# A change to a kernel

A Trainium2 kernel in raw Bass. Each change is traced through the code before it is run; then its result is given, and at the end why.

## The inputs

From the reference program:

~~~python
D_MODEL = 1024
BATCH = 1
SEQ = 1024
DEPTH = 1
N_MIXERS = 2
EPS = 1e-6
ATT_Q_HEADS = 16
ATT_KV_HEADS = 4
ATT_GROUP = ATT_Q_HEADS // ATT_KV_HEADS
ATT_HEAD_DIM = 64
WINDOW = 128
ATT_BLOCK = 128
REL_BUCKETS = 32
REL_MAX_DIST = 128
RET_HEADS = 4
RET_QK_DIM = D_MODEL // RET_HEADS
RET_V_DIM = 2 * RET_QK_DIM
RET_CHUNK = 128
ROPE_BASE = 10000.0
FFN_HIDDEN = -(-8 * D_MODEL // (3 * 256)) * 256
CHUNK = 64
N_MOD = 6
M_HEADS = 4
M_QK_DIM = 128
M_V_DIM = 256
M_QK_WIDTH = M_HEADS * M_QK_DIM
M_V_WIDTH = M_HEADS * M_V_DIM
CONV_WIDTH = 4
A_HEADS = 8
Q_LORA = 384
KV_LORA = 256
QK_NOPE = 128
QK_ROPE = 64
V_HEAD = 128
A_V_WIDTH = A_HEADS * V_HEAD
ROPE_THETA = 10000.0
Q_BLOCK = 128
N_BRANCHES = 2
IN_SIZES = (M_QK_WIDTH, M_QK_WIDTH, M_V_WIDTH, M_V_WIDTH, M_HEADS, M_HEADS,
            Q_LORA, KV_LORA, QK_ROPE, N_BRANCHES * D_MODEL)
D_IN = sum(IN_SIZES)
IN_SPLIT_POINTS = tuple(sum(IN_SIZES[:i + 1]) for i in range(len(IN_SIZES) - 1))
N_GROUPS = 4
def setup_inputs(seed=0):
    out = dict(first_inputs(seed))
    for name, value in second_inputs(seed + 1).items():
        if name != "x":
            out[name + "_2"] = value
    return out
def setup_inputs(seed=0):
    import zlib
    import numpy as np
    out = dict(_drawn_inputs(seed))
    spreads = {}
    factors = {'att_sink': 64.0,
     'mix_norm_pre': 3.931,
     'mix_norm_post': 2.864,
     'ffn_norm_pre': 2.675,
     'ffn_norm_post': 3.423,
     'mod_b_2': 3.458,
     'norm1_g_2': 8.0,
     'conv_b_2': 8.0,
     'igate_b_2': 64.0,
     'fgate_b_2': 7.545,
     'q_norm_g_2': 8.0,
     'kv_norm_g_2': 8.0,
     'w_uq_2': 3.751,
     'norm2_g_2': 5.39,
     'b_group_2': 7.762,
     'b_router_2': 8.0,
     'final_norm_g_2': 7.517}
    for name, (base, spread) in spreads.items():
        noise = np.random.default_rng([zlib.crc32(name.encode()), seed]).standard_normal(out[name].shape)
        drawn = base * np.exp(spread * noise) if base else spread * noise
        out[name] = __import__('jax').numpy.asarray(drawn.astype(out[name].dtype))
    for name, factor in factors.items():
        out[name] = (out[name] * factor).astype(out[name].dtype)
    return out
~~~

## The kernel

This version passes the check below. Parts that the changes do not touch are left out, as marked.

~~~python
from contextlib import ExitStack
import numpy as np
import concourse.bass as bass
from concourse import mybir
F32 = mybir.dt.float32
F32R = mybir.dt.float32r
I32 = mybir.dt.int32
U32 = mybir.dt.uint32
ACT = mybir.ActivationFunctionType
ALU = mybir.AluOpType
AX = mybir.AxisListType
P = 128
D = 1024
KD = D // P
S = 1024
NB = S // P
HALF = 512
# ... lines 18 to 20 left out
KIB = 1024
BASE = 16512
X_AT = BASE
A_AT = X_AT + 32 * KIB
B_AT = A_AT + 64 * KIB
W_AT = B_AT + 64 * KIB
C_AT = W_AT + 24 * KIB
FREE_AT = C_AT + 4 * KIB
def ds(i, n=1):
    return bass.ds(i, n)
class Chip:
    def __init__(self, nc, ctx):
# ... lines 33 to 44 left out
    def sem(self, name):
        s = self.nc.alloc_semaphore(name=name)
        self.sems.append(s)
        return s
# ... lines 49 to 52 left out
    def weights(self, name, kw, raw_at=None):
        at = W_AT if raw_at else W_AT + 8 * kw
        raw = self.place(name + "_w_raw", [P, 2, kw], F32, raw_at or W_AT)
        hi = self.place(name + "_w_hi", [P, 2, kw], F32R, at)
        lo = self.place(name + "_w_lo", [P, 2, kw], F32R, at + 8 * kw)
# ... lines 58 to 63 left out
        def _(sp):
            sp.dma_start(chip.gains[:], gains_dram.rearrange("p (g k) -> p g k", k=KD)).then_inc(loaded, 16)
            sp.wait_ge(loaded, 16)
        @block.gpsimd
        def _(pool):
            nc.gpsimd.memset(chip.ones[:], 1.0).then_inc(made, 1)
            nc.gpsimd.memset(chip.ident[:], 0.0).then_inc(zeroed, 1)
            pool.wait_ge(zeroed, 1)
            nc.gpsimd.affine_select(out=chip.ident[:], in_=chip.ident[:], compare_op=ALU.not_equal,
                                    fill=1.0, base=0, pattern=[[-1, P]], channel_multiplier=1).then_inc(made, 1)
def modulation(chip, w_dram, bias_dram, cond_dram):
# ... lines 75 to 77 left out
    acc = chip.place("mod_acc", [P, 2, D], F32, W_AT)
# ... lines 79 to 85 left out
        def _(sp):
            sp.dma_start(cond[:], cond_dram).then_inc(small_in, 16)
            sp.dma_start(bias[:], bias_dram).then_inc(small_in, 16)
            for i in range(STEPS):
                if i >= 2:
                    sp.wait_ge(summed, KD * (i - 1))
                sp.dma_start(w[i % 2][:].rearrange("p k n -> p (k n)"), w_dram[i, :, :]).then_inc(w_in[i % 2], 16)
        @block.scalar
        def _(act):
            act.wait_ge(small_in, 32)
            nc.scalar.activation(act_c[:], cond[:], ACT.Silu).then_inc(silu_done, 1)
# ... lines 97 to 115 left out
        def _(pe):
            for i in range(STEPS):
                pe.wait_ge(summed, KD * (i + 1))
                for m in range(KD):
                    mm = nc.tensor.matmul(chip.psum[:, 0, KD * i + m:KD * i + m + 1], acc[:, i % 2, m * P:(m + 1) * P],
                                          chip.ones[:, 0:1], start=True, stop=True)
                mm.then_inc(turned, 1)
class LaterModulation:
    COLS, TILES, SPLIT = 384, 8, 5
    def __init__(self, chip, name, w_dram, cond_at, mod_at, places):
        self.chip, self.w_dram, self.cond_at, self.mod_at = chip, w_dram, cond_at, mod_at
        self.w = (chip.place(name + "_w0", [P, self.SPLIT, self.COLS], F32, places[0]),
                  chip.place(name + "_w1", [P, KD - self.SPLIT, self.COLS], F32, places[1]))
        self.acc = chip.place(name + "_acc", [P, self.COLS], F32, FREE_AT)
        self.w_in, self.summed, self.turned = (chip.sem(f"{name}_{x}") for x in ("w_in", "summed", "turned"))
    def on_sp(self, sp, t):
        sp.wait_ge(self.summed, KD * t + KD)
        cut = self.SPLIT * self.COLS
        for w, part in zip(self.w, (slice(0, cut), slice(cut, KD * self.COLS))):
            sp.dma_start(w[:].rearrange("p k n -> p (k n)"),
                         self.w_dram[ds(t), :, part].rearrange("s p n -> p (s n)")).then_inc(self.w_in, 16)
# ... lines 137 to 140 left out
    def on_dve(self, dve, t):
# ... lines 142 to 151 left out
    def on_pe(self, pe, t):
        pe.wait_ge(self.summed, KD * t + 2 * KD)
        n = self.COLS // P
        for m in range(n):
            mm = pe.matmul(self.chip.psum[:, 4, ds(n * t + m)], self.acc[:, m * P:(m + 1) * P], self.chip.ones[:, 0:1],
                           start=True, stop=True)
        mm.then_inc(self.turned, 1)
# ... lines 159 to 163 left out
def rstd_steps(chip, name, width, n, bank, summed, out):
# ... lines 165 to 167 left out
    def on_dve(dve):
        dve.wait_ge(summed, 1)
        nc.vector.tensor_scalar(out[:], sums, 1.0 / width, EPS, ALU.mult, ALU.add).then_inc(var, 1)
        dve.wait_ge(root, 1)
        nc.vector.reciprocal(out[:], out[:]).then_inc(done, 1)
        dve.wait_ge(done, 1)
    def on_act(act):
        act.wait_ge(var, 1)
        nc.scalar.activation(out[:], out[:], ACT.Sqrt).then_inc(root, 1)
    return on_dve, on_act
def norm_modulate(chip, name, xs, n_k, n, load_x=None, update=None, gain=None, scale_col=None, shift_col=None,
                  hi=None, lo=None, store_x=None, whole=None, beside=None):
# ... lines 180 to 188 left out
    x_in = [chip.sem(f"{name}_x_in{u}") for u in range(4)]
# ... lines 190 to 194 left out
    pairs = (n_k + 1) // 2
# ... lines 196 to 203 left out
    def make_lo(engine, k, sem):
        engine.wait_ge(q["hi"], k + 1)
        engine.tensor_tensor(lo[:, k, :], full(k), hi[:, k, :].bitcast(F32), ALU.subtract).then_inc(q[sem], 1)
    def free_ring(engine, k):
        if whole is None and k >= 4:
            engine.wait_ge(q["hi"], k - 3)
# ... lines 210 to 213 left out
    with nc.Block() as block:
        @block.sync
        def _(sp):
            if beside:
                beside[0](sp)
            if load_x is not None:
                for u in range(4):
                    sp.dma_start(xs[:, 2 * u:2 * u + 2, :], load_x[:, 2 * u:2 * u + 2, :]).then_inc(x_in[u], 16)
# ... lines 222 to 225 left out
        def _(pe):
# ... lines 227 to 234 left out
            for i in range(pairs):
                if 2 * i + 1 < n_k:
                    pe.wait_ge(q["paired"], i + 1)
                else:
                    pe.wait_ge(q["square"], n_k)
# ... lines 240 to 242 left out
                mm.then_inc(q["used"] if i < pairs - 1 else q["summed"], 1)
        @block.scalar
        def _(act):
# ... lines 246 to 249 left out
            for k in range(n_k):
                if load_x is not None:
                    act.wait_ge(x_in[k // 2], 16)
# ... lines 253 to 260 left out
            for k in range(n_k):
# ... lines 262 to 269 left out
                if whole is None:
                    full_made(act, k)
                    nc.scalar.copy(hi[:, k, :], full(k)).then_inc(q["hi"], 1)
# ... lines 273 to 284 left out
        def _(dve):
            if gain is not None:
# ... lines 287 to 289 left out
                else:
                    nc.vector.tensor_copy(coef[:, 0:n_k], gain).then_inc(q["coef"], 1)
# ... lines 292 to 314 left out
            for k in range(n_k + 3):
# ... lines 316 to 322 left out
                        free_ring(dve, k)
                        if scale_col is not None:
                            nc.vector.tensor_scalar(full(k), tt[k % 4][:], coef[:, k:k + 1],
                                                    chip.mod[:, shift_col + k:shift_col + k + 1], ALU.mult, ALU.add).then_inc(q["full_d"], 1)
                        else:
                            nc.vector.tensor_scalar(full(k), tt[k % 4][:], coef[:, k:k + 1], None, ALU.mult).then_inc(q["full_d"], 1)
# ... lines 329 to 335 stand in the diff
    n_kc = n_k // chunks
    w_raw, w_hi, w_lo = chip.weights(name, n_kc * P, raw_at)
    w_in = [chip.sem(f"{name}_w_in{u}") for u in range(2)]
    hi_made, lo_made, used = chip.sem(name + "_w_hi_made"), chip.sem(name + "_w_lo_made"), chip.sem(name + "_used")
    first_lo = chip.sem(name + "_first_lo")
    per = 2 * chunks
    def sums(u):
        return chip.psum[:, 2 * u:2 * u + nh, :].rearrange("p h t -> p (h t)")
    n_pairs = (n_m + 1) // 2
    tail = chunks * (n_m - 2 * (n_pairs - 1))
    def pairs(engine, body):
        if n_pairs > 1:
            with engine.Fori(0, n_pairs - 1) as j:
                body(j, False, per)
        body(n_pairs - 1, True, tail)
    def tiles(engine, j, steps, work):
        for u in range(steps // chunks):
            work(engine, j, u, sums(u), used, chunks * (2 * j + u + 1) + 2)
    with nc.Block() as block:
        @block.sync
        def _(sp):
            sp.sem_inc(hi_made, 2)
            sp.sem_inc(lo_made, 2)
            if "sp" in start:
                start["sp"](sp)
            def body(j, is_last, steps):
                for v in range(steps):
                    s = per * j + v
                    sp.wait_ge(hi_made, s + 1)
# ... lines 365 to 371 stand in the diff
        @block.scalar
        def _(act):
            def split(slot, s, arrived):
                act.wait_ge(w_in[slot], arrived)
# ... lines 376 to 381 stand in the diff
                for v in range(steps):
                    if not (is_last and v == steps - 1):
                        split((v + 1) % 2, per * j + v + 1, 16 * (chunks * j + (v + 1) // 2 + 1))
                    if on_act and v % chunks == chunks - 1:
                        u = v // chunks
                        on_act(act, j, u, sums(u), used, chunks * (2 * j + u + 1) + 2)
            pairs(act, body)
            if "act" in end:
                end["act"](act)
        @block.gpsimd
        def _(pool):
            if "pool" in start:
                start["pool"](pool)
            def body(j, is_last, steps, first=False):
                for v in range(steps):
                    if first and v == 0:
                        pool.wait_ge(first_lo, 1)
                        pool.sem_inc(lo_made, 1)
                        continue
                    pool.wait_ge(hi_made, per * j + v + 3)
                    nc.gpsimd.tensor_tensor(w_lo[:, v % 2, :], w_raw[:, v % 2, :], w_hi[:, v % 2, :].bitcast(F32),
                                            ALU.subtract).then_inc(lo_made, 1)
                    if on_pool and v % chunks == chunks - 1:
                        u = v // chunks
                        on_pool(pool, j, u, sums(u), used, chunks * (2 * j + u + 1) + 2)
            body(0, False, per, first=True)
            with pool.Fori(1, n_pairs - 1) as j:
                body(j, False, per)
            body(n_pairs - 1, True, tail)
            if "pool" in end:
                end["pool"](pool)
        @block.vector
# ... lines 414 to 419 stand in the diff
                pairs(dve, lambda j, is_last, steps: tiles(dve, j, steps, on_dve))
            if "dve" in end:
                end["dve"](dve)
        @block.tensor
        def _(pe):
# ... lines 425 to 431 stand in the diff
                    if c == 0:
# ... lines 433 to 438 stand in the diff
                                                      start=(c == 0 and k == 0 and p3 == 0),
                                                      stop=(c == chunks - 1 and k == n_kc - 1 and p3 == 2))
# ... lines 441 to 452 stand in the diff
    squared, added, copied, coef_made = (chip.sem(f"{name}_{x}") for x in ("squared", "added", "copied", "coef_made"))
    x_in = chip.sem(name + "_x_in")
    def start_sp(sp):
        if load_x is not None:
            sp.dma_start(chip.x[:], load_x).then_inc(x_in, 16)
    def start_pe(pe):
        if beside:
            beside.start_pe(pe)
    def end_dve(dve):
        if beside:
            beside.end_dve(nc.vector)
    def end_sp(sp):
        if load_x is not None:
            sp.wait_ge(x_in, 16)
# ... lines 467 to 470 left out
    def on_act(act, j, u, sums, used, done):
        act.wait_ge(used, done)
        act.wait_ge(added, 2 * j + u + 1)
        nc.scalar.activation(sq[u][:], sums, ACT.Square).then_inc(squared, 1)
        nc.scalar.activation(tile_of(y, 2 * j + u), sums, ACT.Identity, scale=coef[:, ds(2 * j + u)]).then_inc(copied, 1)
    def start_dve(dve):
        nc.vector.tensor_tensor(coef[:], chip.mod[:, gate_col:gate_col + KD], post_gain, ALU.mult).then_inc(coef_made, 1)
        dve.sem_inc(added, 1)
        nc.vector.memset(acc[:], 0.0).then_inc(added, 1)
        if beside:
            beside.start_dve(dve)
    def on_dve(dve, j, u, sums, used, done):
        if beside:
            beside.on_dve(nc.vector, 2 * j + u)
        dve.wait_ge(squared, 2 * j + u + 3)
# ... lines 486 to 494 stand in the diff
        nm = f"ff{half}"
        xs = chip.x[:, :, half * HALF:(half + 1) * HALF]
        h_hi = chip.place(nm + "_h_hi", [P, KD, HALF], F32R, A_AT)
        h_lo = chip.place(nm + "_h_lo", [P, KD, HALF], F32R, A_AT + 16 * KIB)
        g_hi = chip.place(nm + "_g_hi", [P, KF, HALF], F32R, A_AT + 32 * KIB)
        g_lo = chip.place(nm + "_g_lo", [P, KF, HALF], F32R, A_AT + 76 * KIB)
        y = chip.place(nm + "_y", [P, KD, HALF], F32, A_AT)
        acc = chip.place(nm + "_yacc", [P, HALF], F32, FREE_AT + 14 * KIB)
        silu = chip.place(nm + "_silu", [P, HALF], F32, FREE_AT)
        gated = chip.place(nm + "_gated", [P, HALF], F32, FREE_AT + 2 * KIB)
        norm_modulate(chip, nm + "n", xs, KD, HALF, gain=chip.gains[:, 2, :], scale_col=32, shift_col=24, hi=h_hi, lo=h_lo)
        silu_made, gated_made, hi_made, lo_made = (chip.sem(f"{nm}_{s}") for s in ("silu", "gated_", "g_hi_made", "g_lo_made"))
        def start_act(act):
            act.sem_inc(silu_made, 1)
        def on_act(act, j, u, sums, used, done):
            if u == 0:
                act.wait_ge(used, done)
                act.wait_ge(gated_made, j + 1)
                nc.scalar.activation(silu[:], sums, ACT.Silu).then_inc(silu_made, 1)
        def start_dve(dve):
            dve.sem_inc(gated_made, 1)
            dve.sem_inc(lo_made, 1)
        def on_dve(dve, j, u, sums, used, done):
            if u == 1:
                dve.wait_ge(used, done)
                dve.wait_ge(silu_made, j + 2)
                dve.wait_ge(lo_made, j + 1)
                nc.vector.tensor_tensor(gated[:], sums, silu[:], ALU.mult).then_inc(gated_made, 1)
                dve.wait_ge(gated_made, j + 2)
                nc.vector.tensor_copy(tile_of(g_hi, j), gated[:]).then_inc(hi_made, 1)
                dve.wait_ge(hi_made, j + 1)
                nc.vector.tensor_tensor(tile_of(g_lo, j), gated[:], tile_of(g_hi, j).bitcast(F32),
                                        ALU.subtract).then_inc(lo_made, 1)
        gemm(chip, nm + "i", w_in_dram, 2 * KF, KD, h_hi, h_lo, HALF,
             lambda pe, j, u: pe.wait_ge((silu_made, gated_made)[u], j + 1),
             on_act=on_act, on_dve=on_dve, start={"act": start_act, "dve": start_dve})
        project(chip, nm + "o", w_out_dram, KF, g_hi, g_lo, HALF, y, acc, chip.gains[:, 3, :], 40, chunks=2, raw_at=A_AT + 16 * KIB,
                beside=LaterModulation(chip, nm + "m", mod_w_dram[8 * half:8 * half + 8, :, :], KD, (6 + 3 * half) * KD,
# ... lines 533 to 538 left out
def band_bias(chip, rel_dram, onehot_dram, mask_dram, table_dram, bias):
# ... lines 540 to 547 left out
    def on_sp(sp):
        sp.dma_start(rel[:], rel_dram).then_inc(loaded, 16)
        sp.dma_start(onehot[:], onehot_dram).then_inc(loaded, 16)
        sp.dma_start(mask[:], mask_dram).then_inc(loaded, 16)
        sp.wait_ge(tabled, 1)
        sp.dma_start(table_dram, table[:]).then_inc(stored, 16)
        sp.wait_ge(stored, 16)
        src = bass.AP(tensor=table_dram.tensor, offset=0, ap=[[1, P], [HALF, AH], [1, BAND]])
        sp.dma_start(turned[:], src).then_inc(spread, 16)
    def on_pe(pe):
        pe.wait_ge(loaded, 48)
        nc.tensor.matmul(chip.psum[0:AH, 4, :], rel[:], onehot[:], start=True, stop=True).then_inc(product, 1)
    def on_dve(dve):
        dve.wait_ge(product, 1)
        nc.vector.scalar_tensor_tensor(table[:], chip.psum[0:AH, 4, :], 8.0, mask[:], ALU.mult, ALU.add).then_inc(tabled, 1)
        dve.wait_ge(spread, 16)
        nc.vector.tensor_copy(bias[:], turned[:, :, ::-1]).then_inc(made, 1)
    return on_sp, on_pe, on_dve
def token_major(chip, pe, a_hi, a_lo, w_hi, w_lo, n_k, width, before, summed, bank=0):
# ... lines 567 to 575 left out
def band_values(chip, wv_dram, h_hi, h_lo, v, bias_steps):
# ... lines 577 to 582 left out
    w_in, hi_made, lo_made, summed, copied = (chip.sem("bv_" + s) for s in ("w_in", "hi_made", "lo_made", "summed", "copied"))
    with nc.Block() as block:
        @block.sync
        def _(sp):
            sp.dma_start(raw[:], wv_dram).then_inc(w_in, 16)
            bias_sp(sp)
        @block.scalar
        def _(act):
            act.wait_ge(w_in, 16)
            nc.scalar.copy(w_hi[:], raw[:]).then_inc(hi_made, 1)
            for n in range(NB):
                act.wait_ge(summed, n + 1)
                nc.scalar.copy(v[:, n, :], chip.psum[:, n % 2, 0:W]).then_inc(copied, 1)
        @block.gpsimd
        def _(pool):
            pool.wait_ge(hi_made, 1)
            nc.gpsimd.tensor_tensor(w_lo[:], raw[:], w_hi[:].bitcast(F32), ALU.subtract).then_inc(lo_made, 1)
        @block.tensor
        def _(pe):
            bias_pe(pe)
            pe.wait_ge(lo_made, 1)
            token_major(chip, pe, h_hi, h_lo, w_hi, w_lo, KD, W,
                        lambda n: pe.wait_ge(copied, n - 1) if n >= 2 else None, summed)
        @block.vector
        def _(dve):
            bias_dve(dve)
def band_attention(chip, w_dram, sink_dram, h_hi, h_lo, bias, v, y):
# ... lines 610 to 636 left out
    def band(n):
        lo, hi = max(0, n - 1), min(NB, n + 2)
        return lo, hi - lo, (lo - (n - 1)) * P
    with nc.Block() as block:
        @block.sync
        def _(sp):
            sp.dma_start(sinks[:], sink_dram.broadcast_to([P, AH])).then_inc(sink_in, 16)
            with sp.Fori(0, AG) as g:
                for m in range(3):
                    sp.wait_ge(lo_made, 3 * g + m // 2 + 1)
                    sp.dma_start(raw[:, m % 2, :], w_dram[ds(3 * g + m), :, :].rearrange("g p n -> p (g n)"))\
                        .then_inc(w_in[m % 2], 16)
        @block.gpsimd
        def _(pool):
            def split_lo(g):
                for m in range(3):
                    pool.wait_ge(hi_made, 3 * g + m + 1)
                    nc.gpsimd.tensor_tensor(w_lo[:, m, :], raw[:, m % 2, :], w_hi[:, m, :].bitcast(F32),
                                            ALU.subtract).then_inc(lo_made, 1)
            def body(g, more):
                pool.wait_ge(logits, NU * g + 2)
                nc.gpsimd.tensor_copy(bias_g[:], bias[:, ds(HPG * g, HPG), :]).then_inc(staged, 1)
                pool.wait_ge(probs, NU * g + 1)
                pool.wait_ge(pv_done, NU * g + 1)
                nc.gpsimd.tensor_copy(vg[:], v[:, :, ds(DH * g, DH)]).then_inc(staged, 1)
                nc.gpsimd.tensor_copy(lg[:, :, 0], sinks[:, ds(HPG * g, HPG)]).then_inc(staged, 1)
                if more:
                    split_lo(g + 1)
            pool.sem_inc(lo_made, 1)
# ... lines 666 to 669 left out
        def _(act):
# ... lines 671 to 673 left out
            def split_hi(g, m, first=False):
# ... lines 675 to 677 left out
                nc.scalar.copy(w_hi[:, m, :], raw[:, m % 2, :]).then_inc(hi_made, 1)
            def body(g, more):
                for u in range(NU + 10):
# ... lines 681 to 689 left out
                    if 0 <= t < NU:
                        w = band(t // HPG)[1] * P
                        act.wait_ge(turned, NU * g + t + 1)
                        nc.scalar.copy(pt[:, t % 2, 0:w], chip.psum[:, 6 + t % 2, 0:w]).then_inc(pt_made, 1)
# ... lines 694 to 744 left out
        def _(pe):
            def project_tile(g, m):
                pe.wait_ge(lo_made, 3 * g + m + 2)
# ... lines 748 to 794 left out
                        for c in range(2):
                            mm = nc.tensor.transpose(chip.psum[:, 2 + n % 2, c * P:(c + 1) * P],
                                                     o_tm[:, n % 2, c * P:(c + 1) * P], chip.ident[:])
                        mm.then_inc(o_turned, 1)
            pe.sem_inc(o_turned, 2)
            pe.sem_inc(pv_done, 1)
# ... lines 801 to 819 stand in the diff
def latents(chip, w_dram, h_hi, h_lo, lat):
    nc = chip.nc
    copied = chip.sem("lat_copied")
    def on_act(act, j, u, sums, used, done):
        act.wait_ge(used, done)
        nc.scalar.copy(tile_of(lat, 2 * j + u), sums).then_inc(copied, 1)
    gemm(chip, "lat", w_dram, N_LAT, KD, h_hi, h_lo, S, lambda pe, j, u: pe.wait_ge(copied, 2 * j + u + 1),
         on_act=on_act, start={"act": lambda act: act.sem_inc(copied, 2)})
def rotary_key(chip, rope_dram, fold_dram, lat1, table, key):
# ... lines 829 to 832 left out
    def on_sp(sp):
        sp.dma_start(table[:], rope_dram).then_inc(loaded, 16)
        sp.dma_start(fold[:], fold_dram).then_inc(loaded, 16)
    def on_dve(dve):
        dve.wait_ge(loaded, 32)
        nc.vector.tensor_tensor(turned[:], lat1, table[:], ALU.mult).then_inc(made, 1)
        dve.wait_ge(folded, 1)
        nc.vector.tensor_copy(key[:], chip.psum[:, 4:6, :].rearrange("p h t -> p (h t)"))
    def on_pe(pe):
        pe.wait_ge(made, 1)
        for h in range(2):
            mm = nc.tensor.matmul(chip.psum[:, 4 + h, :], fold[:], turned[:, h * HALF:(h + 1) * HALF], start=True, stop=True)
        mm.then_inc(folded, 1)
    return on_sp, on_pe, on_dve
def latent_attention(chip, w_dram, cq, ckv, table, key, y):
# ... lines 848 to 872 left out
    with nc.Block() as block:
        @block.sync
        def _(sp):
            with sp.Fori(0, MH) as h:
                sp.wait_ge(lo_made, h + 1)
                sp.dma_start(raw[:], w_dram[ds(h), :, :].rearrange("h p n -> p (h n)")).then_inc(w_in, 16)
        @block.gpsimd
        def _(pool):
            pool.sem_inc(lo_made, 1)
            with pool.Fori(0, MH) as h:
                pool.wait_ge(hi_made, h + 1)
                nc.gpsimd.tensor_tensor(w_lo[:], raw[:], w_hi[:].bitcast(F32), ALU.subtract).then_inc(lo_made, 1)
        @block.scalar
        def _(act):
            act.sem_inc(pt_a, 2)
            act.sem_inc(y_written, 2)
            def split_hi(h):
                act.wait_ge(w_in, 16 * h + 16)
                nc.scalar.copy(w_hi[:], raw[:]).then_inc(hi_made, 1)
            def body(h, more):
                act.wait_ge(projected, 3 * h + 1)
                nc.scalar.copy(q[:], two(0)).then_inc(ready, 1)
                act.wait_ge(projected, 3 * h + 3)
                nc.scalar.copy(k[:], two(0)).then_inc(ready, 1)
                for n in range(NB):
                    act.wait_ge(v_summed, NB * h + n + 1)
                    nc.scalar.copy(v[:, n, :], chip.psum[:, 6 + n % 2, 0:P]).then_inc(v_ready, 1)
                for u in range(NB + 4):
# ... lines 901 to 909 left out
                    if 0 <= t < NB:
                        w = min(HALF, (t + 1) * P)
                        act.wait_ge(turned, NB * h + t + 1)
                        nc.scalar.copy(pt[:, t % 2, 0:w], chip.psum[:, 4, 0:w]).then_inc(pt_a, 1)
# ... lines 914 to 953 left out
        def _(pe):
            pe.sem_inc(o_turned, 2)
            with pe.Fori(0, MH) as h:
                pe.wait_ge(lo_made, h + 2)
# ... lines 958 to 1021 left out
        def _(sp):
            sp.dma_start(bias[:], bias_dram).then_inc(loaded, 16)
            sp.wait_ge(step, 14)
            for i, row in enumerate((M, T, G)):
                sp.dma_start(rows_dram[i, :, :], r[:, row, :]).then_inc(stored, 16)
            sp.wait_ge(stored, 48)
            sp.dma_start(g_blocks[:], rows_dram[2, :, :].rearrange("h (n p) -> (h n) p", p=P)).then_inc(g_in, 16)
        @block.tensor
        def _(pe):
            pe.wait_ge(g_in, 16)
            nc.tensor.transpose(chip.psum[:, 0, 0:XH * NB], g_blocks[:], chip.ident[0:XH * NB, 0:XH * NB]).then_inc(g_turned, 1)
# ... lines 1033 to 1064 left out
def mlstm(chip, w_dram, wv_dram, conv_dram, rows_dram, g_cols, h_hi, h_lo, y):
# ... lines 1066 to 1098 left out
    def span(c, j):
        first = max(c * HALF, j * P)
# ... lines 1101 to 1108 left out
    with nc.Block() as block:
# ... lines 1110 to 1123 left out
        def _(pool):
# ... lines 1125 to 1140 left out
            def body(h, more):
                pool.wait_ge(s_["y_made"], 4 * h + 1)
                nc.gpsimd.tensor_copy(g_h[:], tile_of(g_cols, h)).then_inc(s_["staged"], 1)
                for i in range(2):
                    nc.gpsimd.tensor_copy(conv[:, i, :], tile_of(conv_all, XH * i + h)).then_inc(s_["staged"], 1)
# ... lines 1146 to 1155 left out
            pool.sem_inc(s_["lo_made"], 1)
# ... lines 1157 to 1160 left out
        def _(act):
            def split_tile(h, m, first=False):
# ... lines 1163 to 1165 left out
                nc.scalar.copy(w_hi[:, m % 2, :], raw[:, m % 2, :]).then_inc(s_["hi_made"], 1)
            def split_v(h):
                act.wait_ge(s_["vw_in"], 16 * h + 16)
                nc.scalar.copy(v_hi[:], v_raw[:]).then_inc(s_["v_hi_made"], 1)
            def body(h, more):
                for i in range(2):
                    act.wait_ge(s_["projected"], NT * h + i + 1)
                    act.wait_ge(s_["padded"], 2 * h + 2)
                    nc.scalar.copy(pre[:, i, TAPS:TAPS + S], two(2 * i)).then_inc(s_["pre_made"], 1)
                split_tile(h, 2)
                split_tile(h, 3)
                for n in range(NB):
# ... lines 1178 to 1181 left out
                    nc.scalar.copy(v[:, n, :], chip.psum[:, 4 + n % 2, 0:VW]).then_inc(s_["v_ready"], 1)
# ... lines 1183 to 1266 left out
        def _(pe):
            with pe.Fori(0, XH) as h:
                def project_tile(m):
                    pe.wait_ge(s_["lo_made"], NT * h + m + 2)
# ... lines 1271 to 1290 left out
                for u in range(NU + 1):
# ... lines 1292 to 1298 left out
                    if u >= 1:
                        x = u - 1
                        c, j = UNITS[x]
                        t0, w = span(c, j)
                        pe.wait_ge(s_["weighted"], NU * h + x + 2)
                        for i in range(XV + 1):
                            lhs = v[:, j, i * P:(i + 1) * P] if i < XV else chip.ones[:]
# ... lines 1306 to 1312 stand in the diff
    part = chip.place(name + "_part", [P, S], F32, FREE_AT + 12 * KIB)
    th_made, mixed, part_in, stored, added = (chip.sem(f"{name}_{x}") for x in ("th_made", "mixed", "part_in", "stored", "added"))
    def on_act(act, j, u, sums, used, done):
        if u == 0:
            act.wait_ge(used, done)
            act.wait_ge(mixed, j + 1)
            if last:
                act.wait_ge(added, j + 1)
            nc.scalar.activation(th[:], sums, ACT.Tanh, scale=0.5).then_inc(th_made, 1)
            if last:
                act.dma_start(part[:], part_dram[ds(j), :, :].rearrange("m p t -> p (m t)")).then_inc(part_in, 16)
        elif not last:
            act.wait_ge(mixed, j + 2)
            act.dma_start(part_dram[ds(j), :, :].rearrange("m p t -> p (m t)"), mix[:, 0, :]).then_inc(stored, 16)
    def on_dve(dve, j, u, sums, used, done):
        if u == 1:
            dve.wait_ge(used, done)
            dve.wait_ge(th_made, j + 2)
            if last:
                dve.wait_ge(added, j + 1)
# ... lines 1333 to 1335 left out
            if last:
                dve.wait_ge(mixed, j + 2)
                dve.wait_ge(part_in, 16 * j + 16)
                nc.vector.tensor_tensor(tile_of(out, j), mix[:, 0, :], part[:], ALU.add).then_inc(added, 1)
    def start_dve(dve):
        dve.sem_inc(mixed, 1)
        if last:
            dve.sem_inc(added, 1)
    def start_act(act):
        act.sem_inc(th_made, 1)
    def start_sp(sp):
        if not last:
            sp.sem_inc(stored, 16)
    def end_sp(sp):
        if not last:
# ... lines 1351 to 1374 stand in the diff
N_OUT = G + NE
FAR = 1000.0
def route(chip, wr_dram, br_dram, h, x, h_tm_dram, x_tm, weights, expert_ids, place_ids, token_ids):
    nc = chip.nc
    wr = chip.place("ro_wr", [P, KD, N_OUT], F32, W_AT)
    br = chip.place("ro_br", [P, N_OUT], F32, W_AT + 2 * KIB)
    at = W_AT + 3 * KIB
    lo = chip.place("ro_logits", [P, NB, N_OUT], F32, at)
# ... lines 1383 to 1408 left out
    with nc.Block() as block:
# ... lines 1410 to 1467 left out
        def _(act):
            for i in range(NB):
# ... lines 1470 to 1472 left out
                nc.scalar.copy(tm[:, i % 2, :], two(2)).then_inc(q["t_copied"], 1)
                act.wait_ge(q["t_turned"], 2 * i + 2)
                nc.scalar.copy(x_tm[:, i, :], two(4)).then_inc(q["t_copied"], 1)
# ... lines 1476 to 1558 left out
def experts(chip, w_dram, h_tm_dram, out_dram, expert_ids, place_ids, token_ids):
# ... lines 1560 to 1582 left out
    x_in = [chip.sem(f"ex_x_in{u}") for u in range(2)]
# ... lines 1584 to 1599 left out
    with nc.Block() as block:
# ... lines 1601 to 1607 left out
            def body(j, c, more):
                b, u = 2 * j + c, c % 2
                if more:
                    load_g(j, c + 1)
                e = sp.value_load(expert_ids[0:1, ds(b)], min_val=0, max_val=NE - 1)
                sp.wait_ge(q["d_lo_made"], DC * b + DC)
                sp.dma_start(d_raw[:, u, :], w_dram[ds(e), :, GC * CH:(GC + DC) * CH].rearrange("e p n -> p (e n)")).then_inc(d_in[u], 16)
# ... lines 1615 to 1708 left out
        def _(act):
# ... lines 1710 to 1725 left out
            def body(j, c, more):
# ... lines 1727 to 1739 left out
                for n in range(DC):
                    act.wait_ge(q["d_used"], DC * b + n + 1)
                    nc.scalar.copy(cols(d_hi, n), cols(d_raw[:, u, :], n)).then_inc(q["d_hi_made"], 1)
# ... lines 1743 to 1748 left out
        def _(dve):
            def split_g(j, c, n):
                b, u = 2 * j + c, c % 2
                dve.wait_ge(q["g_hi_made"], GC * b + n + 1)
                nc.vector.tensor_tensor(cols(g_lo, n), cols(g_raw[:, u, :], n), cols(g_hi, n).bitcast(F32),
                                        ALU.subtract).then_inc(q["g_lo_made"], 1)
            def split_x(j, c):
                dve.wait_ge(q["x_hi_made"], 2 * j + c + 1)
                nc.vector.tensor_tensor(x_lo[:].rearrange("p k t -> p (k t)"), chip.psum[:, 2:4, :].rearrange("p h t -> p (h t)"),
                                        x_hi[:].rearrange("p k t -> p (k t)").bitcast(F32), ALU.subtract).then_inc(q["x_lo_made"], 1)
            def split_a(j, c):
                u = c % 2
                dve.wait_ge(q["a_hi_made"], 2 * j + c + 1)
                nc.vector.tensor_tensor(a_lo[:, u, :], chip.psum[:, 4, u * DE:(u + 1) * DE], a_hi[:, u, :].bitcast(F32),
                                        ALU.subtract).then_inc(q["a_lo_made"], 1)
# ... lines 1764 to 1809 left out
        def _(sp):
            sp.dma_start(fin_r[:], final_dram.broadcast_to([P, D])).then_inc(q["fin_in"], 16)
            for i in range(NB):
                sp.wait_ge(q["made"], i + 1)
                sp.dma_start(out_dram[i * P:(i + 1) * P, :], y[:, i % 2, :]).then_inc(out_done[i % 2], 16)
            for u in range(2):
                sp.wait_ge(out_done[u], 16 * NB // 2)
        @block.tensor
        def _(pe):
            pe.wait_ge(q["diag"], 1)
            for h in range(2):
                mm = nc.tensor.matmul(chip.psum[:, h, :], chip.ones[:], diag[:, 4 * h:4 * h + 4, :].rearrange("p k q -> p (k q)"),
                                      start=True, stop=True)
            mm.then_inc(q["spread"], 1)
        @block.gpsimd
        def _(pool):
            for i in range(NB):
                if i >= 2:
                    pool.wait_ge(q["link"], 4 * (i - 1))
                pool.dma_start(e[:, i % 2, :, :].rearrange("p c d -> p (c d)"),
                               outs_dram[i * TOPK * P:(i + 1) * TOPK * P, :].rearrange("(p c) d -> p (c d)", c=TOPK))\
                    .then_inc(e_in[i % 2], 16)
        @block.scalar
        def _(act):
            for i in range(NB):
                act.wait_ge(q["link"], 4 * i + 4)
                if i >= 1:
                    act.wait_ge(q["root"], 2 * i)
                nc.scalar.activation(sq[:], mixed[:, i % 2, :], ACT.Square, accum_out=st[:, 0, i:i + 1]).then_inc(q["summed"], 1)
                act.wait_ge(q["var"], 2 * i + 1)
                nc.scalar.activation(st[:, 2, i:i + 1], st[:, 1, i:i + 1], ACT.Sqrt).then_inc(q["root"], 2)
# ... lines 1841 to 1880 left out
def two_blocks(nc, A):
    with ExitStack() as ctx:
        chip = Chip(nc, ctx)
        low = 32 * KIB
        bias_rows = nc.dram_tensor("bias_rows", [AH, HALF], F32).ap()
        x_mid = nc.dram_tensor("x_mid", [P, KD, S], F32).ap()
        part = nc.dram_tensor("merged_part", [KD, P, S], F32).ap()
# ... lines 1888 to 1893 left out
        constants(chip, A["gains"])
        modulation(chip, A["mod_w"], A["mod_b"], A["conds"])
        chip.renew_semaphores()
        h = pair("h1", A_AT)
        norm_modulate(chip, "n1", chip.x, KD, S, load_x=x_view, gain=chip.gains[:, 0, :], scale_col=8, shift_col=0,
                      hi=h[0], lo=h[1])
        bias = chip.place("bias", [P, AH, BAND], F32, X_AT)
        v = chip.place("band_v", [P, NB, AG * DH], F32, B_AT + 16 * KIB)
        att = chip.place("band_out", [P, KD, S], F32, B_AT + low)
        att_s = pair("band_out_s", B_AT)
# ... lines 1904 to 1914 stand in the diff
        chip.renew_semaphores()
        h = pair("h2", A_AT)
        norm_modulate(chip, "n2", chip.x, KD, S, gain=chip.gains[:, 4, :], scale_col=56, shift_col=48, hi=h[0], lo=h[1],
                      store_x=x_mid)
        lat = chip.place("lat", [P, N_LAT, S], F32, X_AT)
        latents(chip, A["w_lat"], h[0], h[1], lat)
        table = chip.place("rope_table", [P, S], F32, W_AT + 16 * KIB)
        key = chip.place("rotated_key", [P, S], F32, X_AT + 4 * KIB)
        cq = (chip.place("cq_hi", [P, Q_K, S], F32R, B_AT), chip.place("cq_lo", [P, Q_K, S], F32R, B_AT + 12 * KIB))
        ckv = (chip.place("ckv_hi", [P, KV_K, S], F32R, B_AT + 24 * KIB), chip.place("ckv_lo", [P, KV_K, S], F32R, X_AT + 20 * KIB))
        norm_modulate(chip, "cq", lat[:, 2:2 + Q_K, :], Q_K, S, gain=chip.gains[:, 6, 0:Q_K], hi=cq[0], lo=cq[1])
        rotary = rotary_key(chip, A["rope"], A["fold"], lat[:, 1, :], table, key)
        norm_modulate(chip, "ckv", lat[:, 2 + Q_K:N_LAT, :], KV_K, S, gain=chip.gains[:, 6, Q_K:Q_K + KV_K], hi=ckv[0], lo=ckv[1],
                      beside=rotary)
# ... lines 1929 to 1946 stand in the diff
        x_tm = chip.place("x_tm", [P, NB, D], F32, A_AT)
        weights = chip.place("route_weights", [P, NB, TOPK], F32, A_AT + 60 * KIB)
        expert_ids = chip.place("expert_ids", [1, N_BLK], I32, A_AT + 60 * KIB + 64)
        place_ids = chip.place("place_ids", [P, N_BLK], I32, A_AT + 61 * KIB)
        token_ids = chip.place("token_ids", [P, N_BLK], I32, A_AT + 61 * KIB + 256)
        route(chip, A["w_route"], A["b_route"], whole, chip.x, h_tm, x_tm, weights, expert_ids, place_ids, token_ids)
        experts(chip, A["w_experts"], h_tm, outs, expert_ids, place_ids, token_ids)
        combine(chip, x_tm, weights, outs, 88, A["final_gain"], A["out"])
def layouts(I):
    def feature_tiles(w, chunks=1):
        n_k, n_m = w.shape[0] // P // chunks, w.shape[1] // P
# ... lines 1958 to 2007 left out
        "mod_w1": modulation_steps(I["ada_w"][0][:, 3 * D:], LaterModulation.COLS), "mod_w2": modulation_steps(I["mod_w_2"][0], LaterModulation.COLS),
# ... lines 2009 to 2018 left out
        "w_merge_a": merge_tiles(w_ga, I["w_branch_a_2"][0]), "w_merge_m": merge_tiles(w_gm, I["w_branch_m_2"][0]),
# ... lines 2020 to 2022 left out
        "w_out": feature_tiles(I["w_out_2"][0]),
# ... lines 2024 to 2042 left out
~~~

## The check

Each version is built for the chip and then run in the instruction-level simulator with its race detector on. The run must end, and the outputs must be finite and agree with the reference within bounds. A version can fail by a data race, a semaphore race, a deadlock, NaN or inf, wrong values, a read of memory that it has not written, or a refusal by the build. The simulator fills memory that was never written with NaN and refuses most reads of bytes that still belong to an earlier tile.

## Change 1, to the kernel above

~~~diff
--- before.py
+++ after.py
@@ -329,7 +329,7 @@
                 if whole is None and 3 <= k and k - 3 < n_k and lo_on_dve(k - 3):
                     make_lo(nc.vector, k - 3, "lo_d")
 def gemm(chip, name, w_dram, n_m, n_k, hi, lo, n, banks_read, on_act=None, on_dve=None, on_pool=None,
-         on_sp=None, on_pe=None, start=None, end=None, chunks=1, raw_at=None):
+         on_sp=None, on_pe=None, start=None, end=None, chunks=1, raw_at=None, halves=None):
     nc = chip.nc
     start, end = start or {}, end or {}
     nh = n // HALF
@@ -365,7 +365,7 @@
                     sp.wait_ge(lo_made, s + 1)
                     sp.dma_start(w_raw[:, v % 2, :], w_dram[ds(s), :, :].rearrange("m p n -> p (m n)")).then_inc(w_in[v % 2], 16)
                     if on_sp and v % chunks == chunks - 1:
-                        on_sp(sp, 2 * j + v // chunks)
+                        on_sp(sp, j, v // chunks)
             pairs(sp, body)
             if "sp" in end:
                 end["sp"](sp)
@@ -376,6 +376,8 @@
                 act.wait_ge(used, s + 1)
                 nc.scalar.copy(w_hi[:, slot, :], w_raw[:, slot, :]).then_inc(hi_made, 1)
             split(0, 0, 16)
+            if halves:
+                halves.on_act(act)
             if "act" in start:
                 start["act"](act)
             def body(j, is_last, steps):
@@ -414,6 +416,8 @@
         def _(dve):
             dve.wait_ge(hi_made, 3)
             nc.vector.tensor_tensor(w_lo[:, 0, :], w_raw[:, 0, :], w_hi[:, 0, :].bitcast(F32), ALU.subtract).then_inc(first_lo, 1)
+            if halves:
+                halves.on_dve(dve)
             if "dve" in start:
                 start["dve"](dve)
             if on_dve:
@@ -425,7 +429,7 @@
             pe.sem_inc(used, 2)
             if "pe" in start:
                 start["pe"](pe)
-            def body(j, is_last, steps):
+            def body(j, is_last, steps, first=False):
                 for v in range(steps):
                     u, c = v // chunks, v % chunks
                     pe.wait_ge(lo_made, per * j + v + 3)
@@ -433,6 +437,8 @@
                         banks_read(pe, j, u)
                     for k in range(n_kc):
                         for p3, (w, a) in enumerate(((w_hi, hi), (w_hi, lo), (w_lo, hi))):
+                            if first:
+                                halves.on_pe(pe, u, k, p3)
                             for h in range(nh):
                                 mm = nc.tensor.matmul(chip.psum[:, 2 * u + h, :], w[:, v % 2, k * P:(k + 1) * P],
                                                       (a[u] if isinstance(a, tuple) else a)[:, c * n_kc + k, h * HALF:(h + 1) * HALF],
@@ -441,12 +447,18 @@
                     mm.then_inc(used, 1)
                     if on_pe and c == chunks - 1:
                         on_pe(pe, 2 * j + u)
-            pairs(pe, body)
+            if halves:
+                body(0, False, per, first=True)
+                with pe.Fori(1, n_pairs - 1) as j:
+                    body(j, False, per)
+                body(n_pairs - 1, True, tail)
+            else:
+                pairs(pe, body)
             if "pe" in end:
                 end["pe"](pe)
 def tile_of(t, i):
     return t[:, ds(i), :].rearrange("p m t -> p (m t)")
-def project(chip, name, w_dram, n_k, hi, lo, n, y, acc, post_gain, gate_col, chunks=1, raw_at=None, load_x=None, beside=None):
+def project(chip, name, w_dram, n_k, hi, lo, n, y, acc, post_gain, gate_col, chunks=1, raw_at=None, load_x=None, beside=None, halves=None):
     nc = chip.nc
     sq = [chip.place(f"{name}_sq{u}", [P, n], F32, FREE_AT + (5 + 4 * u) * KIB) for u in range(2)]
     coef = chip.place(name + "_coef", [P, KD], F32, FREE_AT + 13 * KIB + 256)
@@ -486,9 +498,9 @@
         dve.wait_ge(added, 2 * j + u + 2)
         nc.vector.tensor_tensor(acc[:], acc[:], sq[u][:], ALU.add).then_inc(added, 1)
     gemm(chip, name, w_dram, KD, n_k, hi, lo, n, lambda pe, j, u: pe.wait_ge(copied, 2 * j + u + 1),
-         on_act=on_act, on_dve=on_dve, on_sp=beside and beside.on_sp, on_pe=beside and beside.on_pe,
+         on_act=on_act, on_dve=on_dve, on_sp=beside and (lambda sp, j, u: beside.on_sp(sp, 2 * j + u)), on_pe=beside and beside.on_pe,
          start={"act": start_act, "dve": start_dve, "sp": start_sp, "pe": start_pe}, end={"sp": end_sp, "dve": end_dve},
-         chunks=chunks, raw_at=raw_at)
+         chunks=chunks, raw_at=raw_at, halves=halves)
 def ffn(chip, w_in_dram, w_out_dram, mod_w_dram):
     nc = chip.nc
     for half in range(2):
@@ -801,19 +813,21 @@
             pe.wait_ge(zeroed, 2)
             project_tile(0, 0)
             groups(pe, body)
-def split(chip, name, y, hi, lo, n_k):
-    nc = chip.nc
-    hi_made = chip.sem(name + "_hi_made")
-    with nc.Block() as block:
-        @block.scalar
-        def _(act):
-            for k in range(n_k):
-                nc.scalar.copy(hi[:, k, :], y[:, k, :]).then_inc(hi_made, 1)
-        @block.vector
-        def _(dve):
-            for k in range(n_k):
-                dve.wait_ge(hi_made, k + 1)
-                nc.vector.tensor_tensor(lo[:, k, :], y[:, k, :], hi[:, k, :].bitcast(F32), ALU.subtract)
+class Halves:
+    def __init__(self, chip, name, y, hi, lo, n_k, slot=0):
+        self.nc, self.y, self.hi, self.lo, self.n_k, self.slot = chip.nc, y, hi, lo, n_k, slot
+        self.hi_made, self.lo_made = chip.sem(name + "_hi_made"), chip.sem(name + "_lo_made")
+    def on_act(self, act):
+        for k in range(self.n_k):
+            self.nc.scalar.copy(self.hi[:, k, :], self.y[:, k, :]).then_inc(self.hi_made, 1)
+    def on_dve(self, dve):
+        for k in range(self.n_k):
+            dve.wait_ge(self.hi_made, k + 1)
+            self.nc.vector.tensor_tensor(self.lo[:, k, :], self.y[:, k, :], self.hi[:, k, :].bitcast(F32),
+                                         ALU.subtract).then_inc(self.lo_made, 1)
+    def on_pe(self, pe, slot, k, part):
+        if slot == self.slot and part < 2:
+            pe.wait_ge((self.hi_made, self.lo_made)[part], k + 1)
 MH, Q_K, KV_K = 8, 3, 2
 N_LAT = 2 + Q_K + KV_K
 MLA_SCALE = 192.0 ** -0.5
@@ -1306,7 +1320,7 @@
                             mm = nc.tensor.matmul(chip.psum[:, 2 + 3 * c + i, t0:t0 + w], lhs, wt[:, x % 2, 0:w],
                                                   start=(j == 0), stop=(j == 4 * c + 3))
                         mm.then_inc(s_["applied"], 1)
-def merge(chip, name, w_dram, h, branch, out, part_dram, last):
+def merge(chip, name, w_dram, h, branch, out, part_dram, last, halves):
     nc = chip.nc
     th = chip.place(name + "_th", [P, S], F32, FREE_AT)
     mix = chip.place(name + "_mix", [P, 2, S], F32, FREE_AT + 4 * KIB)
@@ -1351,24 +1365,31 @@
             sp.wait_ge(stored, 16 * (KD + 1))
     gemm(chip, name, w_dram, 2 * KD, KD, (h[0], branch[0]), (h[1], branch[1]), S,
          lambda pe, j, u: pe.wait_ge((th_made, mixed)[u], j + 1), on_act=on_act, on_dve=on_dve,
-         start={"act": start_act, "dve": start_dve, "sp": start_sp}, end={"sp": end_sp})
-def gated_output(chip, w_dram, hi, lo, gate_col, load_x):
+         start={"act": start_act, "dve": start_dve, "sp": start_sp}, end={"sp": end_sp}, halves=halves)
+def gated_output(chip, w_dram, hi, lo, gate_col, load_x, halves):
     nc = chip.nc
     coef = chip.place("go_coef", [P, KD], F32, FREE_AT)
-    x_in, halved, added = (chip.sem("go_" + x) for x in ("x_in", "halved", "added"))
+    halved, added = (chip.sem("go_" + x) for x in ("halved", "added"))
+    x_in = [chip.sem(f"go_x_in{u}") for u in range(2)]
     def start_sp(sp):
-        sp.dma_start(chip.x[:], load_x).then_inc(x_in, 16)
+        for u in range(2):
+            sp.sem_inc(x_in[u], 16)
+    def on_sp(sp, j, u):
+        m = 2 * j + u
+        sp.wait_ge(halves.lo_made, m + 1)
+        sp.wait_ge(x_in[u], 16 * j + 16)
+        sp.dma_start(tile_of(chip.x, m), load_x[:, ds(m), :].rearrange("p m t -> p (m t)")).then_inc(x_in[u], 16)
     def start_dve(dve):
         dve.sem_inc(added, 2)
         nc.vector.tensor_scalar(coef[:], chip.mod[:, gate_col:gate_col + KD], 0.5, None, ALU.mult).then_inc(halved, 1)
-        dve.wait_ge(x_in, 16)
         dve.wait_ge(halved, 1)
     def on_dve(dve, j, u, sums, used, done):
         dve.wait_ge(used, done)
+        dve.wait_ge(x_in[u], 16 * j + 32)
         nc.vector.scalar_tensor_tensor(tile_of(chip.x, 2 * j + u), sums, coef[:, ds(2 * j + u)], tile_of(chip.x, 2 * j + u),
                                        ALU.mult, ALU.add).then_inc(added, 1)
     gemm(chip, "go", w_dram, KD, KD, hi, lo, S, lambda pe, j, u: pe.wait_ge(added, 2 * j + u + 1),
-         on_dve=on_dve, start={"dve": start_dve, "sp": start_sp})
+         on_dve=on_dve, on_sp=on_sp, start={"dve": start_dve, "sp": start_sp}, halves=halves)
 G, EPG, TOPK, DE = 4, 8, 2, 256
 NE = G * EPG
 N_BLK = (TOPK * S + NE * (P - 1)) // P
@@ -1904,11 +1925,11 @@
         bias_steps = band_bias(chip, A["rel"], A["onehot"], A["outside"], bias_rows, bias)
         band_values(chip, A["band_wv"], h[0], h[1], v, bias_steps)
         band_attention(chip, A["band_wqk"], A["sink"], h[0], h[1], bias, v, att)
-        split(chip, "band_s", att, att_s[0], att_s[1], KD)
         y = chip.place("att_y", [P, KD, S], F32, A_AT)
         y_acc = chip.place("att_acc", [P, S], F32, FREE_AT + 14 * KIB)
         project(chip, "wo", A["wo"], KD, att_s[0], att_s[1], S, y, y_acc, chip.gains[:, 1, :], 16, load_x=x_view,
-                beside=LaterModulation(chip, "wom", A["mod_w1"], 0, 3 * KD, (A_AT + 32 * KIB, A_AT + 40 * KIB)))
+                beside=LaterModulation(chip, "wom", A["mod_w1"], 0, 3 * KD, (A_AT + 32 * KIB, A_AT + 40 * KIB)),
+                halves=Halves(chip, "band_s", att, att_s[0], att_s[1], KD))
         norm_modulate(chip, "u1", chip.x, KD, S, update=(y, y_acc))
         chip.renew_semaphores()
         ffn(chip, A["ffn_in"], A["ffn_out"], A["mod_w2"])
@@ -1929,18 +1950,18 @@
         branch = chip.place("branch", [P, KD, S], F32, B_AT + low)
         latent_attention(chip, A["w_la"], cq, ckv, table, key, branch)
         branch_s = pair("branch_s", B_AT)
-        split(chip, "la_s", branch, branch_s[0], branch_s[1], KD)
         chip.renew_semaphores()
-        merge(chip, "ga", A["w_merge_a"], h, branch_s, None, part, last=False)
+        merge(chip, "ga", A["w_merge_a"], h, branch_s, None, part, last=False,
+              halves=Halves(chip, "la_s", branch, branch_s[0], branch_s[1], KD, slot=1))
         g_cols = chip.place("g_cols", [P, XH, NB], F32, FREE_AT + 18 * KIB)
         gate_rows(chip, lat[:, 0, :], A["gate_bias"], decay_rows, g_cols)
         mlstm(chip, A["w_ml"], A["w_mlv"], A["conv"], decay_rows, g_cols, h[0], h[1], branch)
-        split(chip, "ml_s", branch, branch_s[0], branch_s[1], KD)
         merged = chip.place("merged", [P, KD, S], F32, X_AT)
-        merge(chip, "gm", A["w_merge_m"], h, branch_s, merged, part, last=True)
+        merge(chip, "gm", A["w_merge_m"], h, branch_s, merged, part, last=True,
+              halves=Halves(chip, "ml_s", branch, branch_s[0], branch_s[1], KD, slot=1))
         merged_s = pair("merged_s", A_AT)
-        split(chip, "me_s", merged, merged_s[0], merged_s[1], KD)
-        gated_output(chip, A["w_out"], merged_s[0], merged_s[1], 64, x_mid)
+        gated_output(chip, A["w_out"], merged_s[0], merged_s[1], 64, x_mid,
+                     halves=Halves(chip, "me_s", merged, merged_s[0], merged_s[1], KD))
         chip.renew_semaphores()
         whole = chip.place("h3", [P, KD, S], F32, B_AT)
         norm_modulate(chip, "n3", chip.x, KD, S, gain=chip.gains[:, 5, :], scale_col=80, shift_col=72, whole=whole)
~~~

### Trace

1. The hunks in order.
 - `gemm` gains `halves`. `on_sp` now gets `(j, v // chunks)`.
 - ACT runs `halves.on_act` after `split(0, 0, 16)`, and DVE runs `halves.on_dve` after `first_lo`.
 - The PE `body` gets `first`, with `halves.on_pe` before each k/part group. With `halves` the first pair is peeled.
 - `project` adapts the `on_sp` signature and forwards `halves`.
 - `split`, a block of its own, becomes class `Halves` with semaphores `hi_made` and `lo_made`.
 - `merge` forwards `halves`.
 - `gated_output` replaces one load of `chip.x` by eight per-tile loads on two semaphores `x_in[u]`.
 - `two_blocks` drops four `split` calls and passes `Halves` to wo, ga, gm (slot 1 in ga and gm) and go.

2. `on_sp` signature. `project` passes `lambda sp, j, u: beside.on_sp(sp, 2 * j + u)`, so t = 2j+u as before. With chunks=2 (ffn out), v=1 gives u=0 and v=3 gives u=1. When `beside` is None the expression stays None. `gated_output` takes (j, u) directly. No other printed `gemm` call passes `on_sp`. Closed.

3. PE peel. For wo and go, n_m=8 gives n_pairs=4, so the calls are body(0, first), a Fori over j=1..2, then body(3, tail=2). For merge, n_m=16 gives n_pairs=8: 0, 1..6, 7. The Pool stream already uses this form. At j=0, `lo_made` waits are 3 and 4, the same values as inside the loop. `first` is false wherever `halves` is None, because that branch calls `pairs`. `on_pe(pe, 0+u)` passes a plain int to `ds`, which is legal just as `body(n_pairs - 1, ...)` already does.

4. Does PE read a half before it is made? Part 0 multiplies w_hi by `hi` and waits halves `hi_made >= k+1`. Part 1 uses `lo` and waits `lo_made >= k+1`. Part 2 uses `hi` tile k again, already covered.
 - In wo and go the slot is 0: v=0 waits through k=7, so `lo_made` has reached 8 before v=1.
 - In merge, slot 0 streams `h`, which no Halves writes. Slot 1 streams `branch_s`, with n_kc=8 and c=0, so index k is the tile index and k=7 waits for 8.
 - All later pairs come after those waits on the same queue. Closed.

5. The in-place lo. The body of `pair` is left out. If lo sits at +32 KiB, `band_out_s` lo (B_AT+32K) coincides with `att` (B_AT+low), and the same holds for `branch`. For tile k, ACT reads y[k] and increments `hi_made` on completion. DVE waits k+1, then reads y[k] and hi[k] and writes lo[k] over the same addresses element for element. ACT's later reads are of tiles k+1 and up, bytes DVE has not yet been released to write. Hi tiles lie in the lower 32 KiB, disjoint from y. Every cross-engine pair is ordered.

6. Can the start phase lock up? Take go.
 - SP: `hi_made`=2 and `lo_made`=2, so weight step 0 is issued (needs 1 and 1). Then `on_sp(0,0)` waits halves `lo_made >= 1`.
 - ACT: `split(0,0,16)` needs that first weight DMA (issued) and `used >= 1` (PE increments 2 at once). Its eight copies have no wait.
 - DVE: `hi_made >= 3` is met by the split, then `first_lo`, then tiles 0..7 follow ACT's copies. SP is released.
 - SP step 1 needs `hi_made >= 2`, issues slot 1, then waits halves `lo_made >= 2`. DVE's halves depend on no later SP action, so the chain closes.
 - PE needs gemm `lo_made >= 3`, which Pool gives after `first_lo`.

 In wo, SP after step 0 waits `summed >= 8`, given by DVE's `start_dve` after the halves. ACT's start lines 467 to 470 are partly left out, but ACT's copies precede them and DVE's halves need only ACT's copies, so no start-side wait on DVE can close a cycle through them. In merge, `start_act` only increments. No deadlock from the printed lines.

7. Semaphore counts of `x_in[u]`. SP increments each by 16. At j=0 it waits 16, and its DMA brings 32. At j=1 it waits 32, then 48. At j=3 it waits 64, then 80. DVE waits 16j+32: 32, 48, 64, 80. Only one DMA is in flight per semaphore, as the Trainium skill's DMA page demands where it warns that two DMAs sharing one semaphore can fill each other's counts. SP's own 16 are in place before any DMA is issued, and 32 cannot be reached without DMA 0. After j=3, DVE's last waits consume both totals. No ambiguity.

8. The overwrite at X_AT. `merged` is [P,KD,S] at X_AT and `chip.x` is taken as the X_AT tensor (its placing is left out), 4 KiB per tile. Loading tile m overwrites `merged` tile m, read by ACT's copy m and DVE's subtract m. `lo_made >= m+1` rises at completion of that subtract, which itself waited for ACT's copy. Could tile m+1 be hit early? `tile_of(chip.x, m)` covers only tile m, so m=0 leaves tiles 1..7 alone. DVE then reads tile 2j+u after `x_in[u] >= 16*j+32` and writes it in place. No other DMA returns to it. Between pairs, m=2 is loaded while DVE may update m=0: different bytes.

9. Is the new DMA form legal? It has a register-held tile index on both the SBUF and DRAM sides, with 128 partitions outermost and 4 KiB contiguous rows, all fp32. On SP it needs no cast. The Trainium skill's DMA page describes entry 0 of the DGE table as the SBUF base, so SBUF is addressable that way; partitions come from dim 0. Descriptor counts are tiny. `x_mid` was stored in `n2`, whose store waits are left out, but the former whole load read the same bytes no earlier.

10. Removed blocks and other memory. wo's block now holds the ACT/DVE halves in B, weights at W_AT, `y` at A_AT (32 KiB), LaterModulation weights at A_AT+32K and +40K, the `chip.x` load at X_AT and scratch at FREE_AT: none lies in B. In ga and gm, `h` occupies A, scratch is FREE_AT, and `merged` is X_AT; B is touched only by halves and PE. In go, merged_s is in A and the target is X. ACT's first `on_act` for slot 1 writes nothing in B either. `band_v` at B_AT+16K is overwritten by hi only after the attention block has ended.

11. Is PSUM or operand legality touched? Halves copy SBUF to SBUF with the same shapes as before. `hi.bitcast(F32)` is unchanged and outputs are F32R. Matmul start/stop flags are unchanged, and added waits sit between matmuls of one open group, which does not disturb the accumulated bits.

12. Semaphore supply and lifetime. `Halves` for ga is built after `renew_semaphores()`, as an argument, so its semaphores are fresh. The last epoch gains about five (two for la_s, one each for ml_s and me_s, one for x_in). The total cannot be formed, since mlstm's list is left out, but the growth is small.

13. Weighing. No access is left unordered, no wait is unreachable and no count is off. The riskiest new access is the load of `tile_of(chip.x, m)` over `merged`, closed by `sp.wait_ge(halves.lo_made, m + 1)`, with DVE's read closed by `dve.wait_ge(x_in[u], 16 * j + 32)`. The residual doubt is the builder's handling of the doubly dynamic DMA and the semaphore total. The forecast is a pass.

Verdict before the run: it passes the check (chance of passing: 88 in 100).

### Result

The version passed the check. It also gave the right result on a Trainium2 chip.

## Why change 1 passed

A near version failed with a semaphore race:

~~~text
SemaphoreRace: DVE (I-13520) waits for semaphore $163 go_x_in >= 16, which can be met by SP (I-10499) (incremented it to 16) and also by SP (I-10499) (incremented it to 16), SP (I-10516) (incremented it to 64): on hardware the wait may pass after either.
~~~

From that version to this one:

~~~diff
--- before.py
+++ after.py
@@ -366,5 +366,5 @@
                     sp.dma_start(w_raw[:, v % 2, :], w_dram[ds(s), :, :].rearrange("m p n -> p (m n)")).then_inc(w_in[v % 2], 16)
                     if on_sp and v % chunks == chunks - 1:
-                        on_sp(sp, 2 * j + v // chunks)
+                        on_sp(sp, j, v // chunks)
             pairs(sp, body)
             if "sp" in end:
@@ -499,5 +499,5 @@
         nc.vector.tensor_tensor(acc[:], acc[:], sq[u][:], ALU.add).then_inc(added, 1)
     gemm(chip, name, w_dram, KD, n_k, hi, lo, n, lambda pe, j, u: pe.wait_ge(copied, 2 * j + u + 1),
-         on_act=on_act, on_dve=on_dve, on_sp=beside and beside.on_sp, on_pe=beside and beside.on_pe,
+         on_act=on_act, on_dve=on_dve, on_sp=beside and (lambda sp, j, u: beside.on_sp(sp, 2 * j + u)), on_pe=beside and beside.on_pe,
          start={"act": start_act, "dve": start_dve, "sp": start_sp, "pe": start_pe}, end={"sp": end_sp, "dve": end_dve},
          chunks=chunks, raw_at=raw_at, halves=halves)
@@ -1370,8 +1370,14 @@
     nc = chip.nc
     coef = chip.place("go_coef", [P, KD], F32, FREE_AT)
-    x_in, halved, added = (chip.sem("go_" + x) for x in ("x_in", "halved", "added"))
-    def on_sp(sp, m):
+    halved, added = (chip.sem("go_" + x) for x in ("halved", "added"))
+    x_in = [chip.sem(f"go_x_in{u}") for u in range(2)]
+    def start_sp(sp):
+        for u in range(2):
+            sp.sem_inc(x_in[u], 16)
+    def on_sp(sp, j, u):
+        m = 2 * j + u
         sp.wait_ge(halves.lo_made, m + 1)
-        sp.dma_start(tile_of(chip.x, m), load_x[:, ds(m), :].rearrange("p m t -> p (m t)")).then_inc(x_in, 16)
+        sp.wait_ge(x_in[u], 16 * j + 16)
+        sp.dma_start(tile_of(chip.x, m), load_x[:, ds(m), :].rearrange("p m t -> p (m t)")).then_inc(x_in[u], 16)
     def start_dve(dve):
         dve.sem_inc(added, 2)
@@ -1380,9 +1386,9 @@
     def on_dve(dve, j, u, sums, used, done):
         dve.wait_ge(used, done)
-        dve.wait_ge(x_in, 16 * (2 * j + u + 1))
+        dve.wait_ge(x_in[u], 16 * j + 32)
         nc.vector.scalar_tensor_tensor(tile_of(chip.x, 2 * j + u), sums, coef[:, ds(2 * j + u)], tile_of(chip.x, 2 * j + u),
                                        ALU.mult, ALU.add).then_inc(added, 1)
     gemm(chip, "go", w_dram, KD, KD, hi, lo, S, lambda pe, j, u: pe.wait_ge(added, 2 * j + u + 1),
-         on_dve=on_dve, on_sp=on_sp, start={"dve": start_dve}, halves=halves)
+         on_dve=on_dve, on_sp=on_sp, start={"dve": start_dve, "sp": start_sp}, halves=halves)
 G, EPG, TOPK, DE = 4, 8, 2, 256
 NE = G * EPG
~~~

The change could most easily break in the per-tile loads of `chip.x` in `gated_output`. The near version gave all eight loads one `x_in`. Its `on_sp` waited for `halves.lo_made` but never for an earlier load, so several loads could be in flight. DVE's first wait, `16 * (2 * j + u + 1)`, is 16 at j=0, u=0. The message says `go_x_in >= 16` can be met by SP I-10499 alone, or with I-10516 having raised it to 64. The DMA page of the Trainium skill gives the chip-side rule: up to 16 engines post their increments independently, so two DMAs in flight on one semaphore can fill each other's counts.

The passing version keeps two semaphores, each starting at 16 from `sp.sem_inc(x_in[u], 16)`. Before each load SP runs `sp.wait_ge(x_in[u], 16 * j + 16)`: 16, 32, 48, 64 for j=0..3. Each load raises its own semaphore to 32, 48, 64, 80, which are DVE's waits `16 * j + 32`. One load per semaphore is outstanding, so 32 means tile u has landed.

The overwrite of `merged` is kept apart by `sp.wait_ge(halves.lo_made, m + 1)`, since DVE's subtract m itself follows ACT's copy m.

The trace in hindsight. Step 7 decided it: it counted `x_in[u]` and saw one DMA in flight per semaphore. Step 8 closed the overwrite of `merged`.

Step 12 is false in "The last epoch gains about five": the count of five holds, but another `chip.renew_semaphores()` follows `gated_output`, so this is not the last epoch.

Step 9 rested on left-out store waits of `n2`, and its comparison with the former load does not close the point: tile 0 may now load after only one tile is split. Step 6 took `summed` from left-out lines of LaterModulation. Steps 5, 8 and 12 also leaned on left-out `pair`, the placing of `chip.x` and the `mlstm` semaphores.

The pass settles the doubts on the build of the register-indexed DMA and on the semaphore supply.

To carry over. When one DMA is split into several that signal progress tile by tile, check that the issuing queue waits for the earlier DMA on each semaphore, or for something that follows the consumer's wait for that DMA, before issuing the next, and recount the consumer's waits including any starting increment.
